# A change to a kernel

A Trainium2 kernel in raw Bass. Each change is traced through the code before it is run; then its result is given, and at the end why.

## The inputs

From the reference program:

~~~python
D_MODEL = 2048
BATCH = 1
SEQ = 512
DEPTH = 2
N_MIXERS = 2
ROPE_THETA = 500000.0
NORM_EPS = 1e-6
BLOCK = 128
POS_OFFSET_MAX = 1024
NEG_INF = -1e30
MLA_HEADS = 16
MLA_Q_RANK = 512
MLA_KV_RANK = 512
MLA_NOPE = 128
MLA_ROPE = 64
MLA_V = 128
MLA_WIDTH = MLA_HEADS * MLA_V
MLA_IN = MLA_Q_RANK + MLA_KV_RANK + MLA_ROPE + MLA_WIDTH
SWA_Q_HEADS = 32
SWA_KV_HEADS = 4
SWA_GROUP = SWA_Q_HEADS // SWA_KV_HEADS
SWA_HEAD_DIM = 64
SWA_WINDOW = 128
SWA_ROPE_DIM = SWA_HEAD_DIM // 4
SWA_WIDTH = SWA_Q_HEADS * SWA_HEAD_DIM
SWA_KV_WIDTH = SWA_KV_HEADS * SWA_HEAD_DIM
SWA_IN = SWA_WIDTH + 2 * SWA_KV_WIDTH + SWA_WIDTH
N_MLA = (DEPTH + 1) // 2
N_SWA = DEPTH // 2
DEPTH_2 = 1
CHUNK = 64
D_MIX = D_MODEL
SB_WIDTH = D_MIX // 2
LRU_WIDTH = D_MIX - SB_WIDTH
SB_HEAD_DIM = 128
SB_HEADS = SB_WIDTH // SB_HEAD_DIM
LRU_BLOCKS = 8
LRU_BLOCK_DIM = LRU_WIDTH // LRU_BLOCKS
CONV_WIDTH = 4
LRU_C = 8.0
Q_BLOCK = 128
EPS = 1e-6
D_IN = 4 * SB_WIDTH + 2 * LRU_WIDTH
def setup_inputs(seed=0):
    out = dict(first_inputs(seed))
    for name, value in second_inputs(seed + 1).items():
        if name != "x":
            out[name + "_2"] = value
    return out
def setup_inputs(seed=0):
    import zlib
    import numpy as np
    out = dict(_drawn_inputs(seed))
    spreads = {}
    factors = {'layer_norm': 3.785,
     'mla_q_norm': 8.0,
     'mla_kv_norm': 7.579,
     'swa_sinks': 6.419,
     'norm_gain_2': 5.326,
     'q_norm_gain_2': 8.0,
     'k_norm_gain_2': 8.0,
     'conv_b_2': 9.647,
     'lru_b_a_2': 64.0,
     'lru_b_x_2': 64.0}
    for name, (base, spread) in spreads.items():
        noise = np.random.default_rng([zlib.crc32(name.encode()), seed]).standard_normal(out[name].shape)
        drawn = base * np.exp(spread * noise) if base else spread * noise
        out[name] = __import__('jax').numpy.asarray(drawn.astype(out[name].dtype))
    for name, factor in factors.items():
        out[name] = (out[name] * factor).astype(out[name].dtype)
    return out
~~~

## The kernel

This version passes the check below. Parts that the changes do not touch are left out, as marked.

~~~python
from contextlib import ExitStack
import numpy as np
import concourse.bass as bass
from concourse import mybir
from concourse.alu_op_type import AluOpType as ALU
F32 = mybir.dt.float32
F32R = mybir.dt.float32r
I32 = mybir.dt.int32
ACT = mybir.ActivationFunctionType
AX = mybir.AxisListType
P = 128
S = 512
D = 2048
KC = D // P
NB = S // P
EPS = 1e-6
NEG = -1e30
THETA = 500000.0
H1, R1, NOPE, ROPE1, V1 = 16, 512, 128, 64, 128
RC = R1 // P
# ... lines 21 to 26 left out
SCALE2 = float(HD2) ** -0.5
H3, HD3, CONV = 8, 128, 4
SCALE3 = float(HD3) ** -0.5
# ... lines 30 to 35 stand in the diff
          "out3": (KC // 2, KC // 2, 2)}
CONST = {}
PARAM = {}
def columns(table, sizes):
    at = 0
# ... lines 41 to 54 left out
BEFORE = {1: ("mla", H1, 0), 2: ("swa", PAIRS, 1), 3: ("stick", H3, 5)}
# ... lines 56 to 60 left out
STEPS = {
# ... lines 62 to 72 left out
        "V": ("rstd ev0 lo0 z1 z2 ev1 lo1 a00 a01 a02 a03 a04 a05 a06 a07 r0 ev2 lo2 ev3 lo3 scaled ev4 lo4 ev5 lo5 "
              "ev6 lo6 ev7 lo7 k_sum0 k_sum1 ev8 kt_lo rkv kr_lo rstd_tok scale").split(),
        "G": "sum0 sum1 sum2 sum3 sum4 sum5 sum6 sum7".split(),
# ... lines 76 to 84 stand in the diff
        "A": "sq0 sq1".split(),
        "V": "x0 x1".split(),
        "G": "sum0 sum1".split(),
# ... lines 88 to 92 left out
    "norm2": {
# ... lines 94 to 97 left out
    "kv": {
        "T": "norm dup0 dup1 dup2 dup3 rstd_tok v0 v1".split(),
        "A": "root dup k_hi0 k_hi1 kd_hi0 kd_hi1 kd_hi2 kd_hi3 v_hi0 v_hi1".split(),
        "V": ("rstd ev0 k_lo0 ev1 k_lo1 ev2 k_sin0 k_cos0 kr0 kd_lo0 k_sin1 k_cos1 kr1 kd_lo1 k_sin2 k_cos2 kr2 "
              "kd_lo2 k_sin3 k_cos3 kr3 kd_lo3 ev3 scale v_lo0 v_lo1").split(),
    },
    "swa": {
        "T": "s00 s01 s10 s11 t00 t01 t10 t11 pv0 pv1".split(),
        "A": ("exp00 exp01 exp02 exp03 sink0 tanh exp10 exp11 exp12 exp13 sink1 pt_hi00 pt_hi01 pt_hi10 pt_hi11 "
              "q_hi0 q_hi1 y_low0 y_low1").split(),
        "V": ("gate ready00 minus00 ready01 minus01 ready10 minus10 sum0 inv0 norm0 ready11 minus11 silu sum1 inv1 "
              "norm1 pt_lo00 pt_lo01 pt_lo10 pt_lo11 q_cos q_turn q_sin qr q_lo0 q_lo1 y_sum00 y_sum01 y_sum10 "
# ... lines 110 to 117 left out
    "norm3": {
# ... lines 119 to 126 left out
    "stick": {
        "T": "z3 z2 z1 z0 t3 t2 t1 t0 lru pv q_norm k_norm vt".split(),
        "A": ("tanh_s abs3 exp3 abs2 exp2 abs1 exp1 abs0 exp0 ln3 ln2 ln1 ln0 weights3 tanh_e weights2 pt_hi3_e "
              "pt_hi2_e weights1 weights0 xc_hi w_hi pt_hi3 pt_hi2 pt_hi1 pt_hi0 tanh_l tanh_r tanh_i q_sq q_sq_hi "
              "a tanh_a m q_root q_hi k_sq k_sq_hi k_root k_hi v_hi").split(),
        "V": ("gate silu_s sp3 seen3 after3 log_w3 masked3 sp2 seen2 after2 log_w2 masked2 sp1 seen1 after1 log_w1 "
              "masked1 sp0 seen0 after0 log_w0 masked0 pt_lo3_e pt_lo2_e xl_ev conv0 conv1 conv2 conv3 xc_lo w_lo "
              "pt_lo3 pt_lo2 pt_lo1 pt_lo0 silu_e gl_ev silu_l log_a q_ev y q_sq_lo a2 m2 ix u h y_lru q_rms qn "
              "k_ev q_lo k_sq_lo v_ev k_rms kn k_lo v_lo").split(),
# ... lines 136 to 146 left out
        for phase, (bodies, _, _) in PHASES.items():
# ... lines 148 to 156 left out
        self.eng, self.me, self.sems, self.steps = eng, me, sems, steps
# ... lines 158 to 163 left out
    def at(self, step, body=None, phase=None):
        return (self.sems[step[0]],
                self.steps.value(phase or self.name, step, self.i if body is None else body))
    def did(self, step, rest=False):
        n = self.names.index(step)
        assert n >= self.count, (self.name, self.me, step, self.names[self.count:])
        done = len(self.names) if rest else n + 1
        up = self.skipped + done - self.count
        self.count, self.skipped = done, 0
        return self.sems[self.me], up
def lin(const, per, i):
    return const + i * per if per and not (isinstance(i, int) and i == 0) else const
def first_pieces(phases):
    at, found = 0, []
    for name, (_, units, tiles) in PHASES.items():
# ... lines 179 to 183 left out
class Tile:
    def __init__(self, phase, i, k=0, odd=None):
        at = 0
        for name, (_, units, tiles) in PHASES.items():
# ... lines 188 to 190 left out
        self.phase, self.i, self.k = phase, i, k
        self.per, self.at = PHASES[phase][2], at + k
        if PHASES[phase][1] == 1:
            self.per = 0
        self.slot = self.at % RAW
        self.static_first = self.per == 0 or isinstance(i, int) and i == 0
        self.odd = i % 2 == 1 if isinstance(i, int) else odd
# ... lines 198 to 203 left out
        if self.phase in OUTPUTS and not (isinstance(self.i, int) and self.i == 0) or self.at < 2:
# ... lines 205 to 213 left out
        for first in reversed(FIRST_OUTPUT_PIECES):
# ... lines 215 to 218 left out
    def count(self, p):
        return lin(self.base() + self.order(p) + 1, PIECES * self.per, self.i)
    def used(self, p):
        return lin(self.base() + self.turn(p) + 1, PIECES * self.per, self.i)
    def slot_free(self, p):
        return lin(self.base() + self.order(p) + 1 - SPLIT, PIECES * self.per, self.i)
    def raw_free(self):
        natural = 2 * PIECES - 1 if self.at == 2 else PIECES * (self.at - 1)
        if self.phase in OUTPUTS and isinstance(self.i, int) and self.i == 1:
            return self.base() + PIECES * (self.k + 1)
        if self.phase in OUTPUTS and not (isinstance(self.i, int) and self.i == 0):
            return lin(self.base() + 2 * PIECES - 1 + self.k - SPLIT, PIECES * self.per, self.i)
        if self.phase in ("kv", "stick") and self.k == 0 and (self.per == 0 or isinstance(self.i, int) and self.i == 0):
            return self.base() - 1
        return lin(natural, PIECES * self.per, self.i)
# ... lines 234 to 237 left out
def constants():
# ... lines 239 to 263 left out
    first = np.where(kk <= q, 0, NEG)
    band = np.where((kk > q) & (kk - P <= q), 0, NEG)
    c[:, CONST["band"]] = np.concatenate([first, band, band], 1)
# ... lines 267 to 271 left out
def build(nc, x, positions, sinks, params, consts, w, out):
    steps = Steps(STEPS)
    x_dram = nc.dram_tensor("x_feature_major", (KC, P, S), F32).ap()
    y_dram = nc.dram_tensor("y_feature_major", (KC, P, S), F32).ap()
    PT_STEP = 3 * P
# ... lines 277 to 282 stand in the diff
        raw = sb("raw", [P, RAW, PIECES * PIECE])
        w_hi, w_lo = sb("w_hi", [P, SPLIT, PIECE], F32R), sb("w_lo", [P, SPLIT, PIECE], F32R)
        con, par = sb("con", [P, NCON]), sb("par", [P, NPARAM])
# ... lines 286 to 299 left out
        with ExitStack() as scope:
            c_hi, c_lo = sb("c_hi", [P, 2 * RC, S], F32R, scope), sb("c_lo", [P, 2 * RC, S], F32R, scope)
            rope_table = sb("rope_table", [P, S], F32, scope)
            y_out = sb("y_out", [P, 2, S], F32, scope)
# ... lines 304 to 306 left out
            qn_hi, qn_lo = sb("qn_hi", [P, S], F32R, scope), sb("qn_lo", [P, S], F32R, scope)
            q_stack_a = sb("q_stack_a", [P, S], F32R, scope)
            kn_hi, kn_lo = sb("kn_hi", [P, S], F32R, scope), sb("kn_lo", [P, S], F32R, scope)
            with ExitStack() as early:
                angle, early_b = sb("angle", [P, S], F32, early), sb("early_b", [P, S], F32, early)
            v_hi, v_lo = sb("v_hi", [P, NB, 2 * V1], F32R, scope), sb("v_lo", [P, NB, 2 * V1], F32R, scope)
            prob = sb("prob", [P, NB * (NB + 1) // 2 * P], F32, scope)
            pT_hi, pT_lo = sb("pT_hi", [P, PT_STEP * 3 + S], F32R, scope), sb("pT_lo", [P, PT_STEP * 3 + S], F32R, scope)
            gate, th = square[:, 0, :], root
            scaled_table, acc_q, acc_kv = prob[:, 0:S], acc, prob[:, S:2 * S]
            c_raw = y_out
            top, minus, total, inv = (sb(n, [P, NB], F32, scope) for n in ("top", "minus", "total", "inv"))
            q_scale, root_tok, rstd_tok = sb("q_scale", [P, NB], F32, scope), sb("root_tok", [P, 2 * NB], F32, scope), sb("rstd_tok", [P, 2 * NB], F32, scope)
            rope_sin = sb("rope_sin", [P, S], F32, scope)
            pos_i, pos_f = early_b[:, :].bitcast(I32), prob[:, 0:S]
            HALF = ROPE1 // 2
            q_cos, q_sin, qr, kn = square[:, 1, :], prob[:, 0:S], prob[:, S:2 * S], prob[:, 0:S]
# ... lines 324 to 343 left out
        with ExitStack() as scope:
# ... lines 345 to 350 left out
            d_pT_hi, d_pT_lo = sb("d_pT_hi", [P, PT_STEP * 3 + S], F32R, scope), sb("d_pT_lo", [P, PT_STEP * 3 + S], F32R, scope)
# ... lines 352 to 369 left out
        po = ctx.enter_context(nc.psum_tensor("po", [P, S], F32))
        def sem(name):
            return ctx.enter_context(nc.semaphore(name))
        sems = {e: sem(f"{n}_steps") for e, n in zip(ENGINES, ("tensor", "scalar", "vector", "gpsimd", "scalar_side", "vector_side"))}
        s_raw = [sem(f"raw{i}") for i in range(RAW)]
        s_ukv = sem("raw_ukv")
        s_hi, s_lo, s_used = sem("pieces_hi"), sem("pieces_lo"), sem("pieces_used")
        s_lru, s_ylru, s_dcon, s_pos, s_scon, s_par, s_const, s_spill, s_ystore, s_xfirst, s_out = (
# ... lines 378 to 383 stand in the diff
        def c(name, n=None):
            s = CONST[name]
# ... lines 386 to 391 left out
        last_y = y_whole[:, KC - 1, :]
        QR, KN, QN = range(3)
        VALUES = range(2)
        def up_piece_of(tile, kind):
            return kind + 1 if tile.odd else kind
        def up_parts(tile):
            r = raw[:, tile.slot, :]
            if tile.odd:
# ... lines 400 to 403 left out
        def weight_dmas(tile):
            i, k = tile.i, tile.k
            dst = raw[:, tile.slot, :]
            if tile.phase == "mla" and k == 1:
# ... lines 408 to 410 left out
                first, second = up_parts(tile)
                if tile.odd:
                    return [(second[:, :, nk:nk + V1], ukv[:, :, bass.ds((i - 1) * nk + NOPE, V1)], s_ukv),
                            (first, uq[:, :, bass.ds(i * nq, NOPE)], s_raw[tile.slot]),
                            (second[:, :, 0:nk], ukv[:, :, bass.ds(i * nk, nk)], s_ukv)]
                return [(first[:, :, 0:nq], uq[:, :, bass.ds(i * nq, nq)], s_raw[tile.slot]),
                        (first[:, :, nq:nq + ROPE1], uq[:, :, bass.ds((i + 1) * nq + NOPE, ROPE1)], s_ukv),
                        (second, ukv[:, :, bass.ds(i * nk, NOPE)], s_ukv)]
            name, col = {
                "in": ("mla_w_in", min(k * P, C_KROPE - P // 2)),
                "mla": ("mla_w_in", C_GATE1 + i * P),
# ... lines 422 to 428 left out
            return [(dst.rearrange("p (c n) -> p c n", c=KC),
                     w[name].rearrange("(c p) n -> p c n", p=P)[:, :, bass.ds(col, P)], s_raw[tile.slot])]
        def load_piece(eng, tile, p):
            piece = slice(p * PIECE, (p + 1) * PIECE)
            eng.dma_start(raw[:, tile.slot, piece], w["mla_w_in_first"][tile.k, :, piece]).then_inc(s_first[tile.k][p], 16)
# ... lines 434 to 438 left out
        def raw_piece(tile, p):
            r = raw[:, tile.slot, :]
            if tile.phase == "mla" and tile.k == 1:
                first, second = up_parts(tile)
# ... lines 443 to 451 left out
        def split(buf, tile, p):
            n = 2 * V1 if tile.phase == "mla" and tile.k == 1 and tile.odd and p in VALUES else P
            return buf[:, tile.piece_slot(p), :].rearrange("p (c n) -> p c n", n=n)
        def hi(q, tile, p):
            if tile.at < 2:
                q.eng.wait_ge(s_first[tile.at][p], 16)
            elif p == 0:
                q.eng.wait_ge(s_raw[tile.slot], tile.loaded())
                if tile.phase == "mla" and tile.k == 1:
                    q.eng.wait_ge(s_ukv, lin(32, 32, tile.i))
# ... lines 462 to 484 left out
        def multiply(q, tile, p, psum, a_hi, a_lo, chunk, start, stop, before=lambda chunk: None,
                     chunks=range(PIECE // P), counted=1):
# ... lines 487 to 497 left out
        def multiply_tile(q, tile, psum, before=lambda chunk: None):
# ... lines 499 to 502 left out
        def copy_hi(q, out, in_, step, scale=1.0, rest=False):
            q.eng.activation(out, in_, ACT.Copy if isinstance(scale, float) else ACT.Identity,
                             scale=scale).then_inc(*q.did(step, rest))
        def sub_lo(q, out, in_, hi_part, step):
            q.eng.tensor_tensor(out, in_, hi_part.bitcast(F32), ALU.subtract).then_inc(*q.did(step))
        def products(q, psum, a, b, start, stop):
            q.eng.matmul(psum, a[0], b[0], start=start, stop=False)
            q.eng.matmul(psum, a[0], b[1], start=False, stop=False)
            return q.eng.matmul(psum, a[1], b[0], start=False, stop=stop)
        def loop(eng, a, b, step=1):
# ... lines 513 to 519 left out
        def sync_program(eng):
            q = Program(eng, "S", sems, steps)
# ... lines 522 to 539 left out
            attention_dmas(q, "mla", 1)
            output_dmas(q, 1, "kv")
            q.body("norm2", 0)
# ... lines 543 to 551 left out
            q.body("norm3", 0)
# ... lines 553 to 567 left out
        def store_y(q, phase, body, tile_at):
            q.eng.wait_ge(*q.at("V.y", body=body, phase=phase))
            q.eng.dma_start(y_dram[tile_at], (y_out if phase == "mla" else s_y)[:, 0, :]).then_inc(s_ystore, 16)
        def load_y(q, n, part):
            attention, units, last = BEFORE[n]
            stores = sum(BEFORE[m][1] - 1 for m in range(1, n + 1)) - (1 if n < 3 and part < 3 else 0)
            q.eng.wait_ge(s_ystore, 16 + 16 * stores)
            q.eng.wait_ge(s_used, Tile(attention, units - 1, last).used(part))
            chunks = slice(4 * part, min(4 * part + 4, KC - 1))
# ... lines 577 to 585 stand in the diff
            unit(1, False)
            if phase == "mla":
                with loop(q.eng, 2, units - 1, 2) as i:
                    unit(i, True, False)
                    unit(i + 1, True, True)
            else:
                with loop(q.eng, 2, units) as i:
# ... lines 593 to 598 stand in the diff
            if n == 1:
                q.eng.wait_ge(*q.at("V.qn_lo", body=units - 1, phase=phase))
                q.eng.dma_start(s_pos_i, positions.to_broadcast([P, S])).then_inc(s_pos, 16)
                q.eng.wait_ge(*q.at("T.s0", body=units, phase=phase))
                q.eng.dma_start(s_sinks[:, 0, :], sinks.to_broadcast([P, H2])).then_inc(s_pos, 16)
        def stick_dmas(q):
            units = PHASES["stick"][1]
# ... lines 606 to 610 left out
            def store(i, attention, lru):
# ... lines 612 to 617 left out
            def unit(i, attention, lru):
                first = isinstance(i, int) and i == 0
                if not first:
# ... lines 621 to 623 left out
                if not first:
                    store(i - 1, attention, lru)
# ... lines 626 to 629 left out
            with loop(q.eng, 2, units) as i:
                unit(i, True, True)
            load_tile(q.eng, Tile("out3", 0, 0))
            q.eng.wait_ge(*q.at("V.y_lru", body=units - 1, phase="stick"))
            q.eng.wait_ge(s_ylru, 16 * (H3 - 1))
            q.eng.dma_start(y_lru[:, 0:H3 - 1, :], y_dram[0:H3 - 1].rearrange("c p s -> p c s")).then_inc(s_yload[0], 16)
            store(units - 1, True, False)
            load_tile(q.eng, Tile("out3", 0, 1))
            load_y(q, 3, 2)
        def output_dmas(q, n, after):
# ... lines 640 to 650 left out
            units = PHASES[phase][1]
# ... lines 652 to 665 left out
            if n == LAYERS:
                store_out(q, units - 2)
                store_out(q, units - 1)
                q.eng.wait_ge(s_out, 16 * 2 * units)
# ... lines 670 to 695 left out
        def load_V(q):
# ... lines 697 to 702 left out
            q.eng.memset(kn_hi[:, :].bitcast(F32), 0.0).then_inc(*q.did("zeros"))
# ... lines 704 to 767 left out
        def in_T(q):
# ... lines 769 to 797 left out
            q.eng.matmul(po[:, :], c("ones"), acc_kv, start=True, stop=True).then_inc(*q.did("norms"))
# ... lines 799 to 808 left out
        def in_A(q):
# ... lines 810 to 813 left out
            for k in range(KROPE + 1):
# ... lines 815 to 825 left out
                if k < KROPE:
                    copy_hi(q, c_hi[:, k, :], c_raw[:, k % 2, :], f"hi{k}", g("gq", k) if k < RC else g("gkv", k - RC))
# ... lines 828 to 840 left out
            copy_hi(q, kt_hi[:, :], k_sum[:, :], "kt_hi")
            rms_A(q, po, R1, "T.norms", "root_kv", root[:, :])
            q.eng.wait_ge(*q.at("T.fold"))
            copy_hi(q, kr_hi[:, :], pt[1][:, :], "kr_hi")
# ... lines 845 to 847 left out
        def in_V(q):
# ... lines 849 to 854 left out
            for k in range(KROPE + 1):
                nxt = Tile("in", 0, k + 5) if k < KROPE - 4 else Tile("mla", 0, 0) if k == KROPE - 4 else None
# ... lines 857 to 880 left out
                if k == 3:
                    q.eng.wait_ge(*q.at("A.table"))
                    q.eng.tensor_tensor(scaled_table, rope_table[:, :], rstd[:, :], ALU.mult).then_inc(*q.did("scaled"))
# ... lines 884 to 889 stand in the diff
            for p in range(Tile("mla", 0, 1).pieces):
                lo(q, Tile("mla", 0, 1), p)
# ... lines 892 to 894 left out
            sub_lo(q, kr_lo[:, :], pt[1][:, :], kr_hi[:, :], "kr_lo")
# ... lines 896 to 907 left out
        OFF = [b * (b + 1) // 2 * P for b in range(NB)]
        SCORE = [ps[0][:, 0:256], ps[0][:, 256:512], ps[1][:, 0:384], ps[2][:, 0:512]]
        PT_BANK = [pt[1][:, 2 * P:], pt[1], pt[0], pt[1]]
        def query_block(pT, b):
# ... lines 912 to 917 stand in the diff
            q.body("mla", i)
            gate_tile, up = Tile("mla", i, 0), Tile("mla", i, 1, odd)
# ... lines 920 to 924 left out
            def values():
                q.eng.wait_ge(s_lo, up.count(VALUES[-1]))
                for b in range(NB):
                    o = ps[b // 2][:, b % 2 * 2 * V1:(b % 2 + 1) * 2 * V1]
                    t_ = slice(b * P, (b + 1) * P)
                    for p in VALUES:
                        for n in range(2):
                            s, cols, ch = up.piece_slot(p), slice(n * 2 * V1, (n + 1) * 2 * V1), RC + 2 * p + n
                            last = products(q, o, (c_hi[:, ch, t_], c_lo[:, ch, t_]), (w_hi[:, s, cols], w_lo[:, s, cols]),
# ... lines 934 to 938 left out
            if isinstance(i, int) and i == 1:
                q.eng.wait_ge(*q.at("V.gate", 0))
                gate_piece(0)
            if attn:
                q_stack = q_stack_a if odd else q_stack_b
                q.eng.wait_ge(*q.at("V.qb_lo" if odd else "V.kn_ev", i - 1))
                for b in reversed(range(NB)):
# ... lines 946 to 951 left out
                    m = products(q, SCORE[b][:, 0:n], (qn_hi[:, t_], qn_lo[:, t_]), (kn_hi[:, 0:n], kn_lo[:, 0:n]), False, True)
                    m.then_inc(*q.did(f"s{b}"))
                if not (isinstance(i, int) and i == 1):
                    gate_piece(0)
                gate_piece(1)
# ... lines 957 to 963 stand in the diff
                    for j in range(b + 1):
                        m = q.eng.transpose(PT_BANK[b][:, j * P:(j + 1) * P], prob[:, OFF[b] + j * P:OFF[b] + (j + 1) * P],
# ... lines 966 to 973 left out
            turn(1, "V.pt_lo3")
# ... lines 975 to 981 left out
            if proj and odd:
                values()
                up_piece(KN, pp[1])
                q.eng.wait_ge(*q.at("V.gate"))
                up_piece(QN, pp[0])
            elif proj:
                up_piece(QR, pp[1])
# ... lines 989 to 1002 stand in the diff
                q.eng.sem_inc(*q.did("pv"))
            if not proj:
                early_output(q, 1, 5, 6)
        def mla_A(q, i, proj, attn, nxt, odd):
            q.body("mla", i)
            up = Tile("mla", i, 1, odd)
# ... lines 1009 to 1018 left out
            if attn:
                for b in reversed(range(NB)):
# ... lines 1021 to 1023 left out
                    q.eng.wait_ge(*q.at("V.minus3" if b == 3 else "V.minus"))
                    q.eng.activation(prob[:, OFF[b]:OFF[b] + w_], SCORE[b][:, 0:w_], ACT.Exp,
                                              bias=minus[:, b:b + 1], scale=q_scale[:, b:b + 1],
                                              accum_out=total[:, b:b + 1]).then_inc(*q.did(f"exp{b}"))
            up_hi(0)
            up_hi(1)
# ... lines 1030 to 1036 stand in the diff
            turned_hi(3)
            if not proj:
                y_hi(q, 1, range(8, 12))
            next_hi(0)
            turned_hi(2)
            turned_hi(1)
            turned_hi(0)
            next_hi(1)
            next_hi(2)
            next_hi(3)
# ... lines 1047 to 1052 stand in the diff
                        q.eng.wait_ge(*q.at("T.values"))
                    if b == 2:
                        multiplied(q, up, VALUES[-1])
                    copy_hi(q, v_hi[:, b, :], ps[b // 2][:, b % 2 * 2 * V1:(b % 2 + 1) * 2 * V1], f"v_hi{b}",
                            rstd_tok[:, NB + b:NB + b + 1])
            elif proj:
                q.eng.wait_ge(*q.at("V.qr"))
                copy_hi(q, q_stack_a[0:ROPE1, :], qr[0:ROPE1, :], "qa_hi")
                copy_hi(q, q_stack_b[ROPE1:P, :], qr[ROPE1:P, :], "qb_hi")
            if proj:
                q.eng.wait_ge(*q.at("V.kn_ev"))
                copy_hi(q, kn_hi[:, :], kn, "kn_hi")
                multiplied(q, up, up_piece_of(up, QN))
                copy_hi(q, qn_hi[:, :], (pp[0] if odd else ps[1])[:, :], "qn_hi")
        def mla_V(q, i, proj, attn, nxt, odd):
            q.body("mla", i)
            gate_tile, up = Tile("mla", i, 0), Tile("mla", i, 1, odd)
# ... lines 1070 to 1075 left out
            if attn:
                for b in reversed(range(NB)):
# ... lines 1078 to 1083 left out
                    if b in (3, 0):
                        r = slice(3, 4) if b else slice(0, 3)
                        q.eng.wait_ge(*q.at(f"V.top{b}"))
                        q.eng.scalar_tensor_tensor(minus[:, r], top[:, r], -1.0, q_scale[:, r],
                                                            ALU.mult, ALU.mult).then_inc(*q.did("minus3" if b else "minus"))
                    if not proj and b >= 2:
                        lo(q, Tile("out1", 0, 1), 3 - b)
                for b in (3, 0):
# ... lines 1092 to 1095 left out
                    for m in ((3,) if b else (2, 1, 0)):
                        pr = prob[:, OFF[m]:OFF[m] + (m + 1) * P]
                        q.eng.tensor_scalar(pr, pr, inv[:, m:m + 1], 0.5, ALU.mult, ALU.mult).then_inc(*q.did(f"norm{m}"))
                    if not proj and b:
# ... lines 1100 to 1109 stand in the diff
            turned_lo(3)
            next_lo(0)
            turned_lo(2)
            turned_lo(1)
            turned_lo(0)
            if not proj:
                y_lo(q, 1, range(8, 12))
            next_lo(1)
            next_lo(2)
            if proj:
# ... lines 1120 to 1125 stand in the diff
                        q.eng.wait_ge(*q.at(f"A.v_hi{b + 1}"))
                    q.eng.scalar_tensor_tensor(v_lo[:, b, :], ps[b // 2][:, b % 2 * 2 * V1:(b % 2 + 1) * 2 * V1],
                                               rstd_tok[:, NB + b:NB + b + 1], v_hi[:, b, :].bitcast(F32),
                                               ALU.mult, ALU.subtract).then_inc(*q.did(f"v_lo{b}"))
            elif proj:
# ... lines 1131 to 1133 left out
                q.eng.tensor_tensor(q_cos, pp[1][:, :], rope_table[:, :], ALU.mult).then_inc(*q.did("q_cos"))
# ... lines 1135 to 1137 left out
                q.eng.wait_ge(*q.at("V.q_sin3"))
                q.eng.tensor_tensor(qr, q_cos, q_sin, ALU.add).then_inc(*q.did("qr"))
            if proj:
                multiplied(q, up, up_piece_of(up, KN))
                if not odd:
                    q.eng.wait_ge(*q.at("V.qr"))
                q.eng.tensor_tensor(kn, (pp[1] if odd else ps[0])[:, :], rstd_kv[:, :], ALU.mult).then_inc(*q.did("kn_ev"))
                if not odd:
                    q.eng.wait_ge(*q.at("A.qa_hi"))
                    sub_lo(q, q_stack_a[ROPE1:P, :], qr[0:ROPE1, :], q_stack_a[0:ROPE1, :], "qa_lo")
                    q.eng.wait_ge(*q.at("A.qb_hi"))
                    sub_lo(q, q_stack_b[0:ROPE1, :], qr[ROPE1:P, :], q_stack_b[ROPE1:P, :], "qb_lo")
                q.eng.wait_ge(*q.at("A.kn_hi"))
                sub_lo(q, kn_lo[:, :], kn, kn_hi[:, :], "kn_lo")
                q.eng.wait_ge(*q.at("A.qn_hi"))
                sub_lo(q, qn_lo[:, :], (pp[0] if odd else ps[1])[:, :], qn_hi[:, :], "qn_lo")
            if attn:
# ... lines 1155 to 1161 stand in the diff
                    q.eng.wait_ge(*q.at("V.y"))
                q.eng.scalar_tensor_tensor(y_out[:, 1, :], th[:, :], 1.0, gate, ALU.add, ALU.mult).then_inc(*q.did("silu"))
        def pipelined(q, body, phase, after, lookahead=True):
            units = PHASES[phase][1]
            if not lookahead:
                body(q, 0, True, False)
                with loop(q.eng, 1, units) as i:
                    body(q, i, True, True)
                body(q, units, False, True)
                return
            body(q, 0, True, False, Tile(phase, 1, 0))
            with loop(q.eng, 1, units - 1) as i:
                body(q, i, True, True, Tile(phase, i + 1, 0))
            body(q, units - 1, True, True, after)
            body(q, units, False, True, None)
        def in_pairs(q, body, *after):
            def unit(i, odd, nxt, attn=True):
                body(q, i, True, attn, *((nxt,) if after else ()), odd)
            unit(0, False, Tile("mla", 1, 0), False)
            unit(1, True, Tile("mla", 2, 0))
            with loop(q.eng, 2, H1 - 3, 2) as i:
                unit(i, False, Tile("mla", i + 1, 0))
                unit(i + 1, True, Tile("mla", i + 2, 0))
            unit(H1 - 2, False, Tile("mla", H1 - 1, 0))
# ... lines 1186 to 1191 left out
        def y_hi(q, n, chunks):
            for j in chunks:
                if j == KC - 1:
                    attention, units, _ = BEFORE[n]
                    q.eng.wait_ge(*q.at("V.y", phase=attention, body=units))
# ... lines 1197 to 1230 left out
        def by_turns(q, phase, i, before, a=0):
# ... lines 1232 to 1253 left out
        def output_A(q, n):
            phase, units = f"out{n}", PHASES[f"out{n}"][1]
# ... lines 1256 to 1283 left out
        def output_V(q, n):
            phase, units = f"out{n}", PHASES[f"out{n}"][1]
            def unit(i):
                q.body(phase, i)
                first, last = (isinstance(i, int) and i == m for m in (0, units - 1))
# ... lines 1289 to 1312 left out
        def x_V(q, n, i, k):
# ... lines 1314 to 1321 left out
            if n == LAYERS and not (isinstance(i, int) and i < 2):
                q.eng.wait_ge(s_out, lin(0, 32, i))
# ... lines 1324 to 1398 left out
        def kv_T(q):
            q.body("kv", 0)
            q.eng.wait_ge(*q.at("V.x0", phase="norm2", body=0))
            for p in range(PIECES):
                multiply(q, Tile("kv", 0, 0), p, pp[0], act_hi, act_lo, 4 * p, p == 0, p == PIECES - 1,
                         lambda ch: q.eng.wait_ge(*q.at(f"V.lo{ch}", phase="norm2", body=0)))
                if p == 1:
                    q.eng.wait_ge(*q.at("G.sum1", phase="norm2", body=0))
# ... lines 1407 to 1460 left out
        def kv_V(q):
# ... lines 1462 to 1503 left out
            for t_ in range(2):
                q.eng.wait_ge(*q.at(f"A.v_hi{t_}"))
                cols = slice(t_ * P, (t_ + 1) * P)
# ... lines 1507 to 1511 left out
        SUM_BANK = [po, ps[2]]
# ... lines 1513 to 1515 left out
        def swa_T(q, i, proj, attn):
# ... lines 1517 to 1542 left out
            def pv():
                if attn:
# ... lines 1545 to 1547 left out
                    for half, parts in enumerate((((0, 0, 0, 2), (1, 2, 1, 1)), ((2, 5, 0, 2), (1, 3, 0, 1), (3, 4, 1, 1)))):
                        bank = SUM_BANK[half][:, :].rearrange("p (h n) -> p h n", h=2)
# ... lines 1550 to 1570 left out
            if not proj:
                q.eng.wait_ge(*q.at("V.gate"))
# ... lines 1573 to 1577 left out
            if not attn:
                q.eng.wait_ge(*q.at("V.v_lo1", phase="kv", body=0))
            elif proj:
                q.eng.wait_ge(*q.at("V.gate"))
# ... lines 1582 to 1593 left out
        def swa_A(q, i, proj, attn, nxt):
# ... lines 1595 to 1601 left out
            def weights(h, half):
                if attn:
                    q.eng.wait_ge(*q.at(f"V.minus{h}{half}"))
# ... lines 1605 to 1616 left out
            def turned_hi(h, half):
# ... lines 1618 to 1630 left out
            if attn:
                q.eng.wait_ge(*q.at("V.gate"))
                q.eng.activation(s_th[:, :], s_gate, ACT.Tanh, scale=0.5).then_inc(*q.did("tanh"))
# ... lines 1634 to 1649 left out
            if proj:
                q.eng.wait_ge(*q.at("V.qr"))
# ... lines 1652 to 1657 left out
        def swa_V(q, i, proj, attn, nxt):
# ... lines 1659 to 1666 left out
            def maxima(h, half):
                if attn:
# ... lines 1669 to 1671 left out
                    q.eng.wait_ge(*q.at(("V.gate", "V.minus00", "V.minus01", "V.norm0")[2 * h + half]))
# ... lines 1673 to 1678 left out
                    m.then_inc(*q.did(f"minus{h}{half}"))
# ... lines 1680 to 1690 left out
            def turned_lo(h, half):
# ... lines 1692 to 1701 left out
            if attn:
                multiplied(q, Tile("swa", i - 1, 1))
                q.eng.tensor_tensor(s_gate, pp[1][:, :], rstd[:, :], ALU.mult).then_inc(*q.did("gate"))
# ... lines 1705 to 1712 left out
            if attn:
                q.eng.wait_ge(*q.at("A.tanh"))
# ... lines 1715 to 1731 left out
            if proj:
# ... lines 1733 to 1735 left out
                q.eng.tensor_tensor(s_q[:, :], pp[0][:, :], s_cos[:, :], ALU.mult).then_inc(*q.did("q_cos"))
# ... lines 1737 to 1740 left out
                q.eng.tensor_tensor(s_q[:, :], s_q[:, :], s_spin, ALU.add).then_inc(*q.did("qr"))
# ... lines 1742 to 1758 left out
            if attn:
                if proj:
                    q.eng.wait_ge(s_ystore, lin(16 * (H1 - 1), 16, i))
                q.eng.wait_ge(*q.at("V.y_sum11"))
                q.eng.tensor_tensor(s_y[:, 0, :] if proj else last_y, s_y_sum[:, :], s_y[:, 1, :], ALU.mult).then_inc(*q.did("y"))
            next_lo(2)
            next_lo(3)
        def swa_G(q, i, proj, attn):
# ... lines 1767 to 1770 left out
            if isinstance(i, int) and i == 1:
                q.eng.wait_ge(*q.at("V.v_lo1", phase="kv", body=0))
# ... lines 1773 to 1865 left out
        def stick_T(q, i, proj, attn):
# ... lines 1867 to 1870 left out
            def turn(b, free):
                if attn:
                    q.eng.wait_ge(*q.at(f"A.weights{b}"))
# ... lines 1874 to 1879 left out
            if attn:
# ... lines 1881 to 1889 left out
                if proj:
                    q.eng.wait_ge(*q.at("V.gate"))
# ... lines 1892 to 1897 left out
            if not proj:
                early_output(q, 3, 0, 1)
                q.eng.wait_ge(*q.at("V.gate"))
# ... lines 1901 to 1922 left out
            if attn:
                q.eng.wait_ge(*q.at("V.pt_lo0"))
                if not isinstance(i, int) or i >= 2:
                    q.eng.wait_ge(*q.at("V.y", i - 1))
                for j in range(NB):
                    first = min(j, 2) * P
# ... lines 1929 to 1934 left out
            def sum_squares(k):
                q.eng.wait_ge(*q.at(("V.q_sq_lo", "V.k_sq_lo")[k]))
                if attn:
                    q.eng.wait_ge(*q.at("V.pt_lo0"))
# ... lines 1939 to 1960 left out
        def stick_A(q, i, proj, attn, nxt):
# ... lines 1962 to 1967 left out
            def turned_hi(b, step=None):
# ... lines 1969 to 1977 left out
            def tanh_s(step):
                q.eng.wait_ge(*q.at("V.gate"))
# ... lines 1980 to 1983 left out
            if attn:
# ... lines 1985 to 1993 left out
                if proj:
                    q.eng.wait_ge(*q.at("A.abs0"))
                    q.eng.activation(d_abs[:, :], d_abs[:, :], ACT.Exp, scale=-1.0).then_inc(*q.did("exp0"))
            if attn:
                hi_(GL, 0, 1)
                q.eng.wait_ge(*q.at("A.exp0"))
# ... lines 2000 to 2010 left out
            if attn:
# ... lines 2012 to 2014 left out
                else:
                    for b in reversed(range(NB)):
                        q.eng.wait_ge(*q.at(f"V.masked{b}"))
                        q.eng.activation(d_prob[:, blocks[b]], d_prob[:, blocks[b]], ACT.Exp).then_inc(*q.did(f"weights{b}"))
# ... lines 2019 to 2024 left out
            if proj:
                q.eng.wait_ge(*q.at("V.conv3"))
                copy_hi(q, d_xc_hi[:, :], d_xc[:, :], "xc_hi")
                q.eng.wait_ge(s_lru, lin(32, 32, i))
# ... lines 2029 to 2083 left out
        def stick_V(q, i, proj, attn, nxt):
# ... lines 2085 to 2092 left out
            def turned_lo(b):
# ... lines 2094 to 2098 left out
            def silu_s(step, tanh):
                q.eng.wait_ge(*q.at(tanh))
# ... lines 2101 to 2106 left out
            if attn:
                multiplied(q, Tile("stick", i - 1, GS))
                q.eng.tensor_tensor(d_gate, pp[1][:, :], rstd[:, :], ALU.mult).then_inc(*q.did("gate"))
# ... lines 2110 to 2192 left out
            if attn:
                q.eng.wait_ge(*q.at("T.pv"))
                if proj:
                    q.eng.wait_ge(s_ystore, lin(16 * (H1 + PAIRS - 2), 16, i))
                else:
                    q.eng.wait_ge(*q.at("V.silu_e"))
                q.eng.scalar_tensor_tensor(d_y[:, 0, :] if proj else last_y, po[:, :], 0.5, d_silu_s[:, :], ALU.mult, ALU.mult).then_inc(*q.did("y"))
# ... lines 2200 to 2204 left out
            if proj:
# ... lines 2206 to 2217 left out
                if attn:
                    q.eng.wait_ge(s_ylru, lin(0, 16, i))
# ... lines 2220 to 2240 left out
            if proj:
# ... lines 2242 to 2247 left out
                q.eng.wait_ge(*q.at("A.v_hi"))
# ... lines 2249 to 2268 left out
            q = Program(eng, "A", sems, steps)
# ... lines 2270 to 2285 left out
            q = Program(eng, "V", sems, steps)
# ... lines 2287 to 2323 left out
def kernel(**inputs):
    import concourse.bacc as bacc
    from concourse.bass_utils import run_bass_kernel_spmd as run
# ... lines 2327 to 2333 left out
    arrays = {"x": a["x"][0].T, "positions": a["positions"], "sinks": a["swa_sinks"], "params": params,
              "consts": constants()}
    for name in WEIGHTS:
# ... lines 2337 to 2343 stand in the diff
    build(nc, ins["x"], ins["positions"], ins["sinks"], ins["params"], ins["consts"],
          {name: ins[name] for name in WEIGHTS + ["mla_w_in_first"]}, out)
    r = run(nc, [arrays], core_ids=[0])
    return np.ascontiguousarray(r.results[0]["out"].reshape(D, S).T).reshape(1, S, D)
~~~

## The check

Each version is built for the chip and then run in the instruction-level simulator with its race detector on. The run must end, and the outputs must be finite and agree with the reference within bounds. A version can fail by a data race, a semaphore race, a deadlock, NaN or inf, wrong values, a read of memory that it has not written, or a refusal by the build. The simulator fills memory that was never written with NaN and refuses most reads of bytes that still belong to an earlier tile.

## Change 1, to the kernel above

~~~diff
--- before.py
+++ after.py
@@ -30,6 +30,13 @@
 LRU_C = 8.0
 RAW, SPLIT, PIECES = 2, 8, 4
 PIECE = 512
+Q32 = 32
+QUADS = P // Q32
+GATHER = 2 * 7 * P
+SLOTS = 10 * Q32
+SLOT_OF = [1, 5, 8, 0]
+TURN_PIECES = ((0, 0, 2), (0, 2, 2), (1, 1, 1), (1, 2, 2), (2, 2, 2), (3, 3, 1))
+PT_GROUP = SLOTS + Q32
 PHASES = {"load": (1, 0, 0), "in": (1, 1, 9), "mla": (H1 + 1, H1, 2), "out1": (KC // 2 - 1, KC // 2, 2),
           "angles2": (1, 0, 0), "norm2": (1, 0, 0), "kv": (1, 1, 4), "swa": (PAIRS + 1, PAIRS, 2),
           "out2": (KC // 2 - 1, KC // 2, 2), "norm3": (1, 0, 0), "stick": (H3 + 1, H3, 6),
@@ -76,9 +83,9 @@
     },
     "mla": {
         "T": "s3 s2 s1 s0 t3 t2 t1 t0 values pv".split(),
-        "A": "exp3 exp2 exp1 exp0 pt_hi3 pt_hi2 pt_hi1 pt_hi0 tanh qa_hi qb_hi v_hi0 v_hi1 v_hi2 v_hi3 kn_hi qn_hi".split(),
-        "V": ("mask3 top3 minus3 mask2 top2 mask1 top1 mask0 top0 minus inv3 norm3 inv0 norm2 norm1 norm0 pt_lo3 "
-              "pt_lo2 pt_lo1 pt_lo0 gate v_lo0 v_lo1 v_lo2 v_lo3 q_cos q_sin0 q_sin1 q_sin2 q_sin3 qr kn_ev qa_lo "
+        "A": "exp3 exp2 exp1 exp0 pt_hi3 pt_hi2 pt_hi1 pt_hi0 tanh turned_hi qa_hi qb_hi v_hi0 v_hi1 v_hi2 v_hi3 kn_hi qn_hi".split(),
+        "V": ("mask3 top3 minus3 mask2 top2 mask1 top1 mask0 top0 minus inv3 norm3 inv0 norm2 norm1 norm0 turned pt_lo3 "
+              "pt_lo2 pt_lo1 pt_lo0 gate turned_lo v_lo0 v_lo1 v_lo2 v_lo3 q_cos q_sin0 q_sin1 q_sin2 q_sin3 qr kn_ev qa_lo "
               "qb_lo kn_lo qn_lo y silu").split(),
     },
     "out1": {
@@ -277,6 +284,8 @@
     with ExitStack() as ctx:
         def sb(name, shape, dt=F32, scope=ctx):
             return scope.enter_context(nc.sbuf_tensor(name, shape, dt))
+        turned, gathered = sb("turned", [P, GATHER]), sb("gathered", [P, GATHER])
+        sb("below", [P, 256])
         with ExitStack() as scope:
             y_whole = sb("y_whole", [P, KC, S], F32, scope)
         act_lo, act_hi = sb("act_lo", [P, KC, S], F32R), sb("act_hi", [P, KC, S], F32R)
@@ -378,6 +387,7 @@
             sem(n) for n in ("lru_weights", "y_lru_stored", "d_const", "pos", "s_const", "params", "const", "x_spilled", "y_stored", "x_first", "out"))
         s_xload = [sem(f"x_loaded{n}") for n in range(2)]
         s_yhi, s_yhi_g, s_ylo_g, s_ylo_v = sem("y_hi"), sem("y_hi_gpsimd"), sem("y_lo_gpsimd"), sem("y_lo_vector")
+        s_turned = sem("gathered_blocks")
         s_first = [[sem(f"first{k}_{p}") for p in range(PIECES)] for k in range(2)]
         s_x = [sem(f"x{n}") for n in range(len(X_GROUPS))]
         s_yload = [sem(f"y_loaded{n}") for n in range(4)]
@@ -577,9 +587,14 @@
             q.eng.dma_start(y_whole[:, chunks, :], y_dram[chunks].rearrange("c p s -> p c s")).then_inc(s_yload[part], 16)
         def attention_dmas(q, phase, n):
             units, tiles = PHASES[phase][1:]
+            def gather(i):
+                q.eng.wait_ge(*q.at("V.turned", body=i, phase=phase))
+                gather_dmas(q, SLOTS)
             def unit(i, store, odd=None):
                 for k in range(tiles):
                     load_tile(q.eng, Tile(phase, i, k, odd))
+                    if phase == "mla" and k == 0 and store:
+                        gather(i - 1)
                 if store:
                     store_y(q, phase, i - 1, i - 2)
             unit(0, False)
@@ -593,6 +608,8 @@
                     unit(i, True)
             for k in range(2):
                 load_tile(q.eng, Tile(f"out{n}", 0, k))
+                if phase == "mla" and k == 0:
+                    gather(units - 1)
             for part in range(3):
                 load_y(q, n, part)
             store_y(q, phase, units - 1, units - 2)
@@ -884,6 +901,8 @@
                 if k == 0:
                     hidden = slice(PT_STEP * 3 + 2 * P, PT_STEP * 3 + 3 * P)
                     q.eng.memset(pT_hi[:, hidden].bitcast(F32), 0.0).then_inc(*q.did("z1"))
+                    q.eng.memset(by_quads(pT_hi)[:, :, 0:Q32].bitcast(F32), 0.0)
+                    q.eng.memset(by_quads(pT_lo)[:, :, 0:Q32].bitcast(F32), 0.0)
                     q.eng.memset(pT_lo[:, hidden].bitcast(F32), 0.0).then_inc(*q.did("z2"))
             q.eng.wait_ge(*q.at("A.kt_hi"))
             sub_lo(q, kt_lo[:, :], k_sum[:, :], kt_hi[:, :], "kt_lo")
@@ -912,6 +931,37 @@
             if b == 0:
                 return pT[:, 0:P].rearrange("p (j n) -> p j n", j=1)
             return pT[:, P:P + NB * PT_STEP].rearrange("p (j n) -> p j n", n=PT_STEP)[:, 0:b + 1, (b - 1) * P:b * P]
+        def blocks_of(weights, j, first, n):
+            at = OFF[first]
+            step = OFF[first + 1] - at if n > 1 else P
+            rows = weights[:, at:at + n * step] if n > 1 else weights[:, at + j * P:at + (j + 1) * P]
+            rows = rows.rearrange("p (b n) -> p b n", b=n)
+            cols = rows[:, :, j * P:(j + 1) * P] if n > 1 else rows
+            return cols.rearrange("p b (g n) -> p b g n", n=Q32)
+        def turn_blocks(q, weights, step):
+            for j, first, n in TURN_PIECES:
+                slot = SLOT_OF[j] + first - j
+                out_ = turned[:, 0:QUADS * SLOTS].rearrange("p (g n) -> p g n", g=QUADS)[:, :, slot * Q32:(slot + n) * Q32]
+                m = q.eng.transpose(out_.rearrange("p g (b n) -> p b g n", n=Q32), blocks_of(weights, j, first, n))
+            m.then_inc(*q.did(step))
+        def gather_dmas(q, run):
+            for a in range(QUADS):
+                for k in range(QUADS):
+                    q.eng.dma_start(gathered[k * Q32:(k + 1) * Q32, a * run:(a + 1) * run],
+                                    turned[a * Q32:(a + 1) * Q32, k * run:(k + 1) * run]).then_inc(s_turned, 16)
+        def gathered_blocks():
+            return gathered[:, 0:QUADS * SLOTS].rearrange("p (a n) -> p a n", a=QUADS)
+        def by_quads(pT):
+            return pT[:, 0:QUADS * PT_GROUP].rearrange("p (a n) -> p a n", a=QUADS)
+        def keys_of(pT, j):
+            at = (SLOT_OF[j] + (j < 3)) * Q32
+            return by_quads(pT)[:, :, at:at + (NB - min(j, 2)) * Q32]
+        def queries_of(bank, j):
+            return bank[:, :].rearrange("p (a n) -> p a n", a=QUADS)[:, :, min(j, 2) * Q32:P]
+        def token_order(quads):
+            return quads.rearrange("p (a b n) -> p b a n", a=QUADS, n=Q32)
+        def as_tokens(tokens):
+            return tokens.rearrange("p (b a n) -> p b a n", a=QUADS, n=Q32)
         def values_of(i_odd):
             return slice(V1, 2 * V1) if i_odd else slice(0, V1)
         def mla_T(q, i, proj, attn, odd):
@@ -957,7 +1007,7 @@
             if not proj:
                 early_output(q, 1, 0, 2)
             def turn(b, free):
-                if attn:
+                if not proj:
                     q.eng.wait_ge(*q.at(f"V.norm{b}"))
                     if free:
                         q.eng.wait_ge(*q.at(free))
@@ -989,14 +1039,18 @@
                 up_piece(KN, ps[0])
                 up_piece(QN, ps[1])
             if attn:
-                q.eng.wait_ge(*q.at("V.v_lo3" if odd else "V.pt_lo0"))
+                q.eng.wait_ge(*q.at("V.v_lo3" if odd else "V.turned_lo" if proj else "V.pt_lo0"))
                 if not isinstance(i, int) or i >= 2:
                     q.eng.wait_ge(*q.at("V.y", i - 1))
                 cols = values_of(odd)
                 for j in range(NB):
                     first = min(j, 2) * P
-                    m = products(q, po[:, first:S], (v_hi[:, j, cols], v_lo[:, j, cols]),
-                                 (pT_hi[:, PT_STEP * j + first:PT_STEP * j + S], pT_lo[:, PT_STEP * j + first:PT_STEP * j + S]), j == 0, j == NB - 1)
+                    if proj:
+                        m = products(q, queries_of(po, j), (v_hi[:, j, cols], v_lo[:, j, cols]),
+                                     (keys_of(pT_hi, j), keys_of(pT_lo, j)), j == 0, j == NB - 1)
+                    else:
+                        m = products(q, po[:, first:S], (v_hi[:, j, cols], v_lo[:, j, cols]),
+                                     (pT_hi[:, PT_STEP * j + first:PT_STEP * j + S], pT_lo[:, PT_STEP * j + first:PT_STEP * j + S]), j == 0, j == NB - 1)
                 m.then_inc(*q.did("pv", rest=not proj))
             else:
                 q.eng.wait_ge(*q.at("A.root_tok", phase="in", body=0))
@@ -1030,7 +1084,7 @@
             up_hi(2)
             up_hi(3)
             def turned_hi(b):
-                if attn:
+                if not proj:
                     q.eng.wait_ge(*q.at(f"T.t{b if b > 1 else 0}"))
                     copy_hi(q, query_block(pT_hi, b),
                             PT_BANK[b][:, 0:(b + 1) * P].rearrange("p (j n) -> p j n", n=P), f"pt_hi{b}")
@@ -1047,6 +1101,9 @@
             if proj:
                 q.eng.wait_ge(*q.at("V.gate"))
                 q.eng.activation(th[:, :], gate, ACT.Tanh, scale=0.5).then_inc(*q.did("tanh"))
+            if proj and attn:
+                q.eng.wait_ge(s_turned, lin(0, 16 * QUADS * QUADS, i))
+                copy_hi(q, by_quads(pT_hi)[:, :, Q32:], gathered_blocks(), "turned_hi")
             if proj and odd:
                 for b in range(NB):
                     if b == 0:
@@ -1100,10 +1157,13 @@
                         lo(q, Tile("out1", 0, 1), 2)
                 if not proj:
                     lo(q, Tile("out1", 0, 1), 3)
+                else:
+                    q.eng.wait_ge(*q.at("V.norm0"))
+                    turn_blocks(q, prob, "turned")
             for p in range(PIECES):
                 up_lo(p)
             def turned_lo(b):
-                if attn:
+                if not proj:
                     q.eng.wait_ge(*q.at(f"A.pt_hi{b if b > 1 else 0}"))
                     sub_lo(q, query_block(pT_lo, b), PT_BANK[b][:, 0:(b + 1) * P].rearrange("p (j n) -> p j n", n=P),
                            query_block(pT_hi, b), f"pt_lo{b}")
@@ -1120,6 +1180,9 @@
                 multiplied(q, gate_tile)
                 q.eng.tensor_tensor(gate, pp[0][:, :], rstd[:, :], ALU.mult).then_inc(*q.did("gate"))
             next_lo(3)
+            if proj and attn:
+                q.eng.wait_ge(*q.at("A.turned_hi"))
+                sub_lo(q, by_quads(pT_lo)[:, :, Q32:], gathered_blocks(), by_quads(pT_hi)[:, :, Q32:], "turned_lo")
             if proj and odd:
                 for b in range(NB):
                     if b % 2 == 0:
@@ -1155,7 +1218,10 @@
                 q.eng.wait_ge(*q.at("T.pv"))
                 if proj and (not isinstance(i, int) or i >= 2):
                     q.eng.wait_ge(s_ystore, lin(0, 16, i))
-                q.eng.tensor_tensor(y_out[:, 0, :] if proj else last_y, po[:, :], y_out[:, 1, :], ALU.mult).then_inc(*q.did("y"))
+                if proj:
+                    q.eng.tensor_tensor(as_tokens(y_out[:, 0, :]), token_order(po[:, :]), as_tokens(y_out[:, 1, :]), ALU.mult).then_inc(*q.did("y"))
+                else:
+                    q.eng.tensor_tensor(last_y, po[:, :], y_out[:, 1, :], ALU.mult).then_inc(*q.did("y"))
             if proj:
                 q.eng.wait_ge(*q.at("A.tanh"))
                 if attn:
@@ -2337,7 +2403,7 @@
         arrays[name] = a[name][0]
     arrays["mla_w_in_first"] = a["mla_w_in"][0][:, 0:2 * P].reshape(KC, P, 2, P).transpose(2, 1, 0, 3).reshape(2, P, KC * P)
     arrays = {name: np.ascontiguousarray(v) for name, v in arrays.items()}
-    nc = bacc.Bacc("TRN2", target_bir_lowering=False, num_devices=1)
+    nc = bacc.Bacc("TRN2", target_bir_lowering=False, num_devices=1, dynamic_dma_scratch_size=1024)
     ins = {name: nc.dram_tensor(name, v.shape, mybir.dt.from_np(v.dtype), kind="ExternalInput").ap()
            for name, v in arrays.items()}
     out = nc.dram_tensor("out", (D, S), F32, kind="ExternalOutput").ap()
~~~

### Trace

**Step 1, inventory.**
- Constants: `Q32`, `QUADS`=4, `GATHER`=1792, `SLOTS`=320, `SLOT_OF`, `TURN_PIECES`, `PT_GROUP`=352.
- Steps: A gains `turned_hi`; V gains `turned` and `turned_lo`.
- SBUF: `turned`, `gathered` [128,1792] and `below` [128,256]. One semaphore, `s_turned`.
- Sync queue: `gather(i-1)` between the two mla tile loads, and once after the loop.
- `in_V`: two extra memsets of columns 0:32 of each quad group of `pT_hi`/`pT_lo`.
- Helpers for the block layout.
- mla_T: `turn` only for `not proj`; `pv` wait and operands change for `proj`.
- mla_A, mla_V: old turned copies only for `not proj`; new `turn_blocks`, `turned_hi`, `turned_lo`; permuted `y`.
- `dynamic_dma_scratch_size=1024`.

**Step 2, space.** The new tensors take 7168+7168+1024 = 15360 bytes per partition. The Trainium skill's SBUF page gives a 16 KiB descriptor scratch; with 1024 it shrinks by 15360. The net growth is exactly 0 bytes. Whether any DMA goes through the Pool queue, which needs that scratch, lies in unseen lines; every printed DMA issue sits in the sync program's helpers. The total does not move.

**Step 3, does the 32×32 turn cover every block?** `OFF` = 0,128,384,768.
- (0,0,2): step 128, rows 0:256, blocks at 0 and 128, slots 1,2.
- (0,2,2): step 384, rows 384:1152, blocks at 384 and 768, slots 3,4.
- (1,1,1): at 256, slot 5.
- (1,2,2): 512 and 896, slots 6,7.
- (2,2,2): 640 and 1024, slots 8,9.
- (3,3,1): 1152:1280, slot 0.

Ten blocks fill ten slots, so all 1280 columns of `turned` are written before the DMA. Input and output shapes are both [128,b,4,32]; out steps are 32 and 320. The innermost run of 32 matches the 32×32 block that VectorE transposes.

**Step 4, the gather.** After the turn, partition quad a, group k, holds rows = keys of quad k and columns = queries of quad a. `gathered[k*32.., a*320..]` takes `turned[a*32.., k*320..]`. Thus partitions become keys and groups become query quads. All 16 pairs are covered, each a [32,320] copy with partitions in dim 0.

**Step 5, the moving operand.** `by_quads(pT)` spans 1408 of 1664 columns. Data sits at 32:352 of each group, so slot s is index s+1.
- j=0: start 64, width 128, indices 2..5 = slots 1..4.
- j=1: start 192, width 96, slots 5..7.
- j=2: start 288, width 64, slots 8,9, ending at 352.
- j=3: start 0, width 64: the zero column block, then slot 0 (b=3).

`queries_of(po, j)` selects b ≥ min(j,2) in each 128-wide group, with widths 128, 96, 64, 64. They match. The j=0 matmul starts the bank over all 512 columns, so later ones accumulate onto set bits. The zeros come from the `in_V` memsets. The old hidden zero block is 1408:1536, just beyond `by_quads`, so neither layout overwrites it.

**Step 6, the last body.** With `proj` false the PE path and old layout run. Columns read are 0:512, 512:896, 1024:1280 and 1408:1664. `query_block` writes every block j ≤ b, and (j=3,b=2) is the untouched zero at 1408. The sub-32 zero columns being overwritten then is harmless, since no later body uses them.

**Step 7, output order.** `po` is ordered (a b n). `token_order` views it as b a n, and `as_tokens` views `y_out` as (b a n). Token b*128+a*32+n maps correctly. The PSUM input has three free dims; the skill's scalar-operand page gives `tensor_tensor` three 3-D patterns. Only one input is in PSUM.

**Step 8, semaphore counts.** Each gather adds 16×16 = 256. `gather` runs in `unit(2..15)` for bodies 1..14, then `gather(15)` after the loop. A waits `lin(0, 256, i)` in bodies 1..15: 256 at i=1, 2048 at i=8, 3840 at i=15. Could a later gather's increments meet an earlier wait? Gather i+1 waits V.turned(i+1), which follows V.turned_lo(i), which waits `A.turned_hi`(i), itself past its wait. No, the totals are exact.

**Step 9, reuse of buffers.** `turned` is rewritten in body i+1 only after V waited for A.turned_hi(i), hence after all gather DMAs. `gathered` is rewritten after V.turned(i+1), behind both readers. `pT_hi` in body i is written after V.turned(i), which follows V.y(i-1), which waited `T.pv`; `pT_lo` likewise. `prob` is rewritten by A's exp(i+1) only after V.minus(i+1), later on V than the transposes. The transposes wait on `V.norm0` explicitly, so the same-engine read after write is fenced.

**Step 10, waits that left with `turn`.** T formerly waited V.norm{b} before writing `ps[0]`, `ps[1]`, where scores lie. Can `values()` now overwrite scores under exp? It waits `s_lo` for the up pieces; V's `up_lo` stands after `turn_blocks`, which is after norm0, and the inverse sums need every exp. In even bodies KN and QN depend on split pieces that A makes after exp0, and exp waited V's `minus`. The banks stay guarded. `pt[0]`, `pt[1]` merely go unused until the last body.

**Step 11, deadlock.** Sync waits V.turned(i-1) before loading `Tile("mla", i, 1)`. V.turned(i-1) needs scores and exps of body i-1, whose tiles were loaded in the preceding unit. `Tile("mla", i, 0)`, which `next_hi` needs in body i-1, is loaded ahead of the gather. Tile (i,1) serves body i. A's wait on `s_turned` follows tanh, which needs V.gate, which precedes `turned_lo` on V; T's printed gate pieces 0 and 1 precede `pv`, while the later ones are in unseen lines. No cycle appears. Step order also agrees: tanh, turned_hi, qa_hi/v_hi; norm0, turned, gate, turned_lo, v_lo0. Odd `pv` waits V.v_lo3, which follows turned_lo.

A hidden wait on a skipped `T.t*` would be met by the next step, since `did` carries skipped counts; such lines are not visible.

**Step 12, forecast.** No fault was met. The riskiest new access is A's read of `gathered` with writes from 16 DMAs; `q.eng.wait_ge(s_turned, lin(0, 16 * QUADS * QUADS, i))` closes it with the full total. What remains open is the builder's acceptance of a three-dimensional fp32 transpose and of the 1 KiB scratch, on which the Trainium skill does not say. The version is expected to pass.

Verdict before the run: it passes the check (chance of passing: 79 in 100).

### Result

The version passed the check. It also gave the right result on a Trainium2 chip.

## Why change 1 passed

A near version was refused by the build:

~~~text
AssertionError: Cannot rearrange SBTensorHandle or PSumTensorHandle across different partitions
  line 604, in attention_dmas: unit(i, True, False)
  line 597, in unit: gather(i - 1)
  line 592, in gather: gather_dmas(q, SLOTS)
  line 949, in gather_dmas: q.eng.dma_start(gathered[:, a * run:(a + 1) * run].rearrange("(g p) n -> p g n", g=QUADS),
~~~

From that version to this one:

~~~diff
--- before.py
+++ after.py
@@ -947,6 +947,7 @@
         def gather_dmas(q, run):
             for a in range(QUADS):
-                q.eng.dma_start(gathered[:, a * run:(a + 1) * run].rearrange("(g p) n -> p g n", g=QUADS),
-                                turned[a * Q32:(a + 1) * Q32, 0:QUADS * run].rearrange("p (g n) -> p g n", g=QUADS)).then_inc(s_turned, 16)
+                for k in range(QUADS):
+                    q.eng.dma_start(gathered[k * Q32:(k + 1) * Q32, a * run:(a + 1) * run],
+                                    turned[a * Q32:(a + 1) * Q32, k * run:(k + 1) * run]).then_inc(s_turned, 16)
         def gathered_blocks():
             return gathered[:, 0:QUADS * SLOTS].rearrange("p (a n) -> p a n", a=QUADS)
@@ -1102,5 +1103,5 @@
                 q.eng.activation(th[:, :], gate, ACT.Tanh, scale=0.5).then_inc(*q.did("tanh"))
             if proj and attn:
-                q.eng.wait_ge(s_turned, lin(0, 16 * QUADS, i))
+                q.eng.wait_ge(s_turned, lin(0, 16 * QUADS * QUADS, i))
                 copy_hi(q, by_quads(pT_hi)[:, :, Q32:], gathered_blocks(), "turned_hi")
             if proj and odd:
~~~

The gather moves 32-partition blocks to other partitions, and that is where the change could most easily break. The passing loop gives every DMA one partition range in dim 0 on each side: `gathered[k * Q32:(k + 1) * Q32, ...]` from `turned[a * Q32:(a + 1) * Q32, ...]`, sixteen DMAs per gather.

The near version used four, each with the destination `.rearrange("(g p) n -> p g n", g=QUADS)`. That splits the partition axis and steps it in a later dim. The message names this rearrange in `gather_dmas` and refuses it: "Cannot rearrange SBTensorHandle or PSumTensorHandle across different partitions". The source rearrange splits only columns.

The deciding rule is the message's. The Trainium skill's DMA page says such a non-leading partition step builds and mis-addresses on the chip; here the builder stopped a tensor-handle rearrange first, so that mis-addressing was not run.

Sixteen DMAs of 16 add 256 per gather, so the wait had to grow with the loop: `lin(0, 16 * QUADS * QUADS, i)` asks 256 at body 1 and 3840 at body 15, the full total. The old product, 64 per body, would have let A read `gathered` early; that mix was not run. The next gather waits `V.turned`, behind `A.turned_hi`, so nothing else can meet the wait.

The trace in hindsight. The forecast was right. Steps 4 and 8 decided it: sixteen plain [32,320] copies and 256 increments each, both of which recount correctly.

Step 9 is false: "prob is rewritten by A's exp(i+1) only after V.minus(i+1)". `exp3` waits `V.minus3`, and within body i V itself writes `kn`, and in even bodies `q_sin` and `qr`, into `prob`. In the attention bodies these follow `turned_lo`, hence `A.turned_hi` and `V.turned`, so the order holds.

The result settles step 12's doubts over the multi-dimensional fp32 transpose and the 1024-byte scratch. Step 2 on Pool DMAs, step 10 on the sums behind `norm` and step 11 on later gate pieces rested on left-out lines.

To carry over. When DMAs move SBUF blocks between partition groups, check that each side takes its partitions from dim 0 alone; when one DMA becomes several, recount the increments and the waits on their semaphore.
